# A change to a kernel

A Trainium2 kernel in raw Bass. Each change is traced through the code before it is run; then its result is given, and at the end why.

## The inputs

From the reference program:

~~~python
D_MODEL = 1024
BATCH = 1
SEQ = 256
DEPTH = 2
CONV_WIDTH = 512
CONV_GROUPS = 8
CONV_K = 3
MLA_HEADS = 8
MLA_Q_LORA = 256
MLA_KV_LORA = 128
MLA_NOPE = 64
MLA_ROPE = 32
MLA_V = 64
MLA_QK = MLA_NOPE + MLA_ROPE
ROPE_THETA = 10000.0
DIL_PATTERNS = ((128, 1), (512, 4), (2048, 16))
DIL_GROUPS = len(DIL_PATTERNS)
DIL_HEADS = 8
DIL_HEAD_DIM = 64
DIL_WIDTH = DIL_HEADS * DIL_HEAD_DIM
N_BRANCH = 3
Q_BLOCK = 128
EPS = 1e-6
SPLIT_SIZES = ((CONV_WIDTH,) * 4
               + (MLA_Q_LORA, MLA_KV_LORA, MLA_ROPE, MLA_HEADS * MLA_V)
               + (DIL_GROUPS * DIL_WIDTH,) * 3 + (DIL_WIDTH,)
               + (N_BRANCH * D_MODEL,))
SPLIT_POINTS = tuple(int(v) for v in np.cumsum(SPLIT_SIZES)[:-1])
N_IN = int(sum(SPLIT_SIZES))
DEPTH_2 = 1
CTX_LEN = 256
GRID_W = 64
HEAD_DIM = 64
GQA_HEADS = 8
GQA_KV_HEADS = 2
GQA_GROUP = GQA_HEADS // GQA_KV_HEADS
DIFF_HEADS = 4
DIFF_V_DIM = 2 * HEAD_DIM
MIX_WIDTH = GQA_HEADS * HEAD_DIM + DIFF_HEADS * DIFF_V_DIM
def setup_inputs(seed=0):
    out = dict(first_inputs(seed))
    for name, value in second_inputs(seed + 1).items():
        if name != "x":
            out[name + "_2"] = value
    return out
def setup_inputs(seed=0):
    import zlib
    import numpy as np
    out = dict(_drawn_inputs(seed))
    spreads = {}
    factors = {'conv_b': 3.55,
     'q_a_norm_g': 8.0,
     'kv_a_norm_g': 8.0,
     'mla_q_norm_g': 7.841,
     'mla_k_norm_g': 7.309,
     'dil_q_norm_g': 8.0,
     'dil_k_norm_g': 6.934,
     'g_attn_2': 4.295,
     'gqa_q_norm_2': 8.0,
     'gqa_k_norm_2': 8.0,
     'diff_subln_2': 22.935,
     'b_router_2': 42.808,
     'b_in_2': 52.11,
     'b_out_2': 64.0,
     'g_ffn_2': 7.562}
    for name, (base, spread) in spreads.items():
        noise = np.random.default_rng([zlib.crc32(name.encode()), seed]).standard_normal(out[name].shape)
        drawn = base * np.exp(spread * noise) if base else spread * noise
        out[name] = jnp.asarray(drawn.astype(out[name].dtype))
    for name, factor in factors.items():
        out[name] = (out[name] * factor).astype(out[name].dtype)
    return out
~~~

## The kernel

This version passes the check below. Parts that the changes do not touch are left out, as marked.

~~~python
from contextlib import ExitStack
import concourse.bass as bass
from concourse import mybir
F32 = mybir.dt.float32
F32R = mybir.dt.float32r
I32 = mybir.dt.int32
ALU = mybir.AluOpType
ACT = mybir.ActivationFunctionType
AX = mybir.AxisListType
P = 128
T = 256
TT = T // P
D = 1024
DC = D // P
LAYERS = 2
EPS = 1e-6
W = 512
HALF = 64
MQK, MROPE, MHEADS = 96, 32, 8
GROUPS, DHEADS = 3, 8
NEXP = 32
TOPK = 4
SLOTS = 64
MAXJOBS = 16
MASKED = -1.0e30
LRING = 2
PARTS = 3
RING = 4
# ... lines 29 to 31 left out
COL_BZ, COL_DQ, COL_DK, COL_DV, COL_CZ, COL_GATE = 2464, 2976, 4512, 6048, 7584, 8096
N_IN = 11168
# ... lines 34 to 41 stand in the diff
LATENT += [("mkv", None, (h, t)) for h in range(2) for t in range(TT)]
LONG = [("lora", ())] + [(kind, (g,)) for kind in ("dq", "dk", "dv") for g in range(GROUPS)]
LONG += [("z", (0,)), ("z", (1,))]
for n_, (kind, who) in enumerate(LONG):
# ... lines 46 to 61 left out
NU = len(UNITS)
NT = 28
# ... lines 64 to 67 left out
QUARTER = {u: 4 * i for i, (_, u) in enumerate(SPLIT)}
NQ_PREP, NQ_FILL, NQ_MERGED = QUARTER[PREP], QUARTER[FILL], QUARTER[MERGED]
# ... lines 70 to 79 stand in the diff
         if UNITS[u][0] in ("mq", "mkv") or UNITS[u][2][-1] == 0]
MEAN_OF = {u: i for i, us in enumerate(MEANS) for u in us}
# ... lines 82 to 92 left out
JOBS = [("mla", h) for h in range(0, MHEADS, 2)]
# ... lines 94 to 97 left out
for job in JOBS:
# ... lines 99 to 113 left out
BUNITS = [("ka", 0, (t,)) for t in (2, 3, 0, 1)]
# ... lines 115 to 120 left out
BADA = len(BUNITS)
BUNITS += [("ada", (7, 8, 11, 12)[n], (n,)) for n in range(4)]
BQKV = len(BUNITS)
# ... lines 124 to 145 left out
BBANK = [BANKS - 1 if x[0] == "ada" else u % BANKS for u, x in enumerate(BUNITS)]
# ... lines 147 to 155 left out
assert PARKED % 2 == 0
LAYER_PARAMS = dict(norm_g=DC, b_gate=3 * DC, conv_w=12, conv_b=4, q_a=2, kv_a=1, dil_q=3, dil_k=3,
                    mla_q=MQK, mla_k=MQK)
# ... lines 159 to 165 stand in the diff
        out[name] = (at, n)
        at += n
    return out, at
# ... lines 169 to 174 left out
def build(nc, c_in, xT, ctxT, consts, layer_params, block_params, w_in, w_uq, w_ukv, w_out_a, w_out_b, w_out_c,
          w_o, w_ada, w_qkv, w_o2, e_in, eb_in, e_out, eb_out, out, sizes=None, debug=None):
    PER = sizes or CHAINED
    with ExitStack() as ctx:
        def sb(name, shape, dt=F32):
            return ctx.enter_context(nc.sbuf_tensor(name, shape, dt))
        def sem(name):
            return ctx.enter_context(nc.semaphore(name))
        with ExitStack() as before_block:
            def early(name, shape, dt):
                return before_block.enter_context(nc.sbuf_tensor(name, shape, dt))
# ... lines 186 to 189 left out
        assert 2 * PARTS * 2 * W + DC * T <= (RING - LRING) * TILE
# ... lines 191 to 198 stand in the diff
        x = sb("x", [P, DC, T])
# ... lines 200 to 205 left out
        with ExitStack() as before_space:
            before_space.enter_context(nc.sbuf_tensor("before_latent", [P, LATENT_AT], F32))
            latent_r = before_space.enter_context(nc.sbuf_tensor("latent_r", [P, 2 * MHEADS, T], F32R))
# ... lines 209 to 215 stand in the diff
        conv = upper[:, 6144:7168].rearrange("p (c t) -> p c t", t=T)
        tanh_z = upper[:, 7168:7680]
        square = upper[:, 7680:8192]
        square2 = upper[:, 7168:8192].rearrange("p (a n) -> p a n", a=2)
        top = [0]
# ... lines 221 to 234 left out
        varx, rsx = square[:, 0:T], square[:, T:2 * T]
        stat = take(2, 16)
# ... lines 237 to 242 stand in the diff
        phase0 = top[0]
# ... lines 244 to 246 left out
        dv = take(TT, 3 * W)
# ... lines 248 to 261 left out
        squares_x = merged_x = dv.rearrange("p a b -> p (a b)")[:, 0:DC * T].rearrange("p (c t) -> p c t", t=T)
        normed_x = dkT[:, 0:DC, :]
        assert top[0] <= 20888, top[0]
        top[0] = phase0
# ... lines 266 to 271 left out
        bvarx = take(T)
# ... lines 273 to 278 left out
        sub_diag = hc[:, 4:8, :].rearrange("p c (t n) -> p (c t) n", t=TT)
# ... lines 280 to 286 stand in the diff
        va = take(4, P)
# ... lines 288 to 296 left out
        top[0] = routed
# ... lines 298 to 317 left out
        gate = take(TT, NEXP)
# ... lines 319 to 337 left out
        jt, jt2 = (space[:, jt_at + i * MAXJOBS * 96:jt_at + (i + 1) * MAXJOBS * 96].rearrange("p (a b) -> p a b", b=96)
                   for i in range(2))
        jobe = take(MAXJOBS)
        jobs_ = take(MAXJOBS)
# ... lines 342 to 344 left out
        def c_(name):
            a, n = CP[name]
            return cst[:, a:a + n]
# ... lines 348 to 351 left out
        def b_(name, i=0, n=None):
            a, m = BP[name]
            return bpar[:, a + i:a + i + (n or m)]
        ident = c_("ident")
        bank = [ctx.enter_context(nc.psum_tensor(f"bank{i}", [P, W], F32)) for i in range(BANKS)]
        score = ctx.enter_context(nc.psum_tensor("score", [P, 2 * W], F32))
        flip = ctx.enter_context(nc.psum_tensor("flip", [P, W], F32))
        mixed = ctx.enter_context(nc.psum_tensor("mixed", [P, W], F32))
# ... lines 360 to 362 left out
        ada_landed = sem("ada_landed")
        par_ready = sem("par_ready")
        c_loaded = sem("c_loaded")
# ... lines 366 to 377 left out
        unit_done = sem("unit_done")
        bank_free = [sem(f"bank_free{i}") for i in range(BANKS + 2)]
        scored = sem("scored")
        score_free = sem("score_free")
# ... lines 382 to 387 stand in the diff
        copied = sem("copied")
# ... lines 389 to 402 left out
        silu_ready = sem("silu_ready")
# ... lines 404 to 460 left out
        x_ready = sem("x_ready")
# ... lines 462 to 468 stand in the diff
            return l * sum(b == BANK[u] for b in BANK) + sum(b == BANK[u] for b in BANK[:u]) + 2
        def done(l, u):
            return (l + 1) * NU + u + 1
# ... lines 472 to 490 left out
            return NN + FIRST_ROUND[j]
# ... lines 492 to 498 stand in the diff
        F_MOE = len(BFLIPS)
        def tok_place(t, q):
            return ((flip[:, :], score[:, 0:W])[t], (score[:, W:2 * W], bank[BBANK[BQKV]][:, :])[t])[q]
# ... lines 502 to 508 left out
        def block_sync(sp):
            sp.wait_ge(mixed_free, MIXED0 + 1)
# ... lines 511 to 532 left out
            def expert(e, m, first=0):
# ... lines 534 to 558 left out
            sp.wait_ge(unit_done, bdone(NBU - 1))
# ... lines 560 to 569 left out
            with sp.If(n_jobs > 0):
                with sp.Fori(0, n_jobs) as i:
                    e = sp.value_load(jobi[0:1, bass.ds(i, 1)], min_val=0, max_val=NEXP - 1)
                    expert(e, i + NEXP)
            for i in range(DC // 2):
# ... lines 575 to 590 stand in the diff
            pe.sem_inc(mused, 4)
            pe.sem_inc(scattered, 1)
            def start(u):
                tl = BUNITS[u][1]
                before = LAYERS * 16 * NT // LRING if tl % RING < LRING else 0
                pe.wait_ge(landed[tl % RING], before + 16 * (tl // RING + 1))
                pe.wait_ge(bank_free[BBANK[u]], bfreed(u) - 1)
            def place(u):
# ... lines 599 to 605 stand in the diff
                if 0 in parts:
# ... lines 607 to 613 stand in the diff
                t = who[0]
                n = 256 if kind == "ka" else W
# ... lines 616 to 624 left out
                if 1 in parts:
                    ins.then_inc(unit_done, 1)
            def turn(u):
                r = BTURNED.index(u)
                pe.wait_ge(bqn_ready, r + 1)
                pe.wait_ge(flip_free, FLIP0 + BFLIPS.index(("turn", u)) + 1)
# ... lines 631 to 642 left out
            def mixed_out(u, part, chunks=(0, 1)):
                b, w8 = place(u)
# ... lines 645 to 696 left out
            for j in range(NBJ + 1):
# ... lines 698 to 704 left out
                if j == NGQA + 1:
                    for u in range(BADA - 4, BADA):
                        pe.wait_ge(bank_free[BBANK[u]], bfreed(u))
# ... lines 708 to 717 left out
            pe.wait_ge(score_free, score_left(S_SUB))
            for i in range(2 * DIFFS):
                ins = pe.matmul(score[:, i:i + 1], hc[:, i // TT, (i % TT) * P:(i % TT + 1) * P], ones[:, 0:1],
# ... lines 721 to 730 stand in the diff
                for i in range(4 * k, 4 * k + 4):
                    ins = pe.matmul(score[:, i * P:(i + 1) * P], ones, sub_diag[:, i, :], start=True, stop=True)
                ins.then_inc(spread_done, 1)
            def tokens(i):
                pe.wait_ge(bank_free[BBANK[BQKV + i]], bfreed(BQKV + i))
                if i == 0:
                    pe.wait_ge(wr_ready, 1)
                    pe.wait_ge(score_free, score_left(S_SUB + 1))
                    pe.wait_ge(flip_free, FLIP0 + F_MOE + 1)
                    pe.wait_ge(mixed_free, MIXED0 + M_LOGITS + 1)
                if i % 2:
                    pe.wait_ge(tok_squared, i)
                for t in range(TT):
                    for c in (2 * i, 2 * i + 1):
                        at = (c % 4) * P
                        ins = pe.transpose(tok_place(t, c // 4)[:, at:at + P], x[:, c, t * P:(t + 1) * P], ident)
                ins.then_inc(x_turned, 1)
                if i == 2:
                    pe.matmul(base_place[:, 0:NEXP], ones, wr_sum, start=True, stop=True).then_inc(base_done, 1)
# ... lines 750 to 786 left out
            def expert_in(m, hh, biased, here=False, behind=False):
# ... lines 788 to 797 left out
                for j in range(3):
# ... lines 799 to 806 left out
                    if j == 1:
                        pe.wait_ge(onehot_ready, biased)
                        for which in range(2):
                            for blk in range(2):
                                at = which * D + blk * W
# ... lines 812 to 915 left out
        def block_scalar(act):
            def stream_root(n, s):
                act.wait_ge(bvar, n)
                act.activation(brsx, bvarx, ACT.Sqrt).then_inc(broot, 1)
            for s, (dst, which) in enumerate(((h, 0), (hc, 1))):
                stream_root(s + 1, s)
                for c in range(DC):
                    act.wait_ge(bscaled, s * DC + c + 1)
                    act.activation(dst[:, c, :], dst[:, c, :], ACT.Identity,
                                   bias=mod[:, c, which:which + 1]).then_inc(bh_ready, 1)
            def evacuate_block(u):
                kind, _, who = BUNITS[u]
                b = bank[BBANK[u]]
                if kind in ("qa", "ka"):
                    n = BNORMED.index(u)
                    act.wait_ge(unit_done, bdone(u))
# ... lines 932 to 936 left out
                    act.activation(rs, var, ACT.Sqrt).then_inc(brootu, 1)
# ... lines 938 to 946 stand in the diff
                act.wait_ge(flipped, FLIP0 + BFLIPS.index(("turn", u)) + 1)
                v = flip[:, :].rearrange("p (a t) -> p a t", t=P)
                n = 2 if kind == "ka" else 4
                dst = dict(qa=qaT, ka=kaT, qb=qbT, kb=kbT)[kind][:, 0:n, t * P:(t + 1) * P]
# ... lines 951 to 959 left out
            def squares_of_job(j):
                act.wait_ge(mixed_free, MIXED0 + j + 2)
# ... lines 962 to 997 left out
            for i in range(NBU - BQKV):
                act.wait_ge(x_turned, i + 1)
                for t in range(TT):
                    half = tok_place(t, i // 2)[:, (i % 2) * T:(i % 2 + 1) * T]
# ... lines 1002 to 1060 left out
        def block_vector(dve, link, steps, base):
            def to(shape, v, axis=1):
                return v.unsqueeze(axis).broadcast_to(shape)
# ... lines 1064 to 1067 left out
            dve.tensor_reduce(lam[:, 0:2], lamt, AX.X, ALU.add).then_inc(lam_in, 1)
            DONE_ADA = LAYERS * 4 * ADAS
            link(dve.tensor_tensor(mod[:, 0:DONE_ADA, :], mod[:, 0:DONE_ADA, :],
                                   to([P, DONE_ADA, 2], b_("b_ada", 0, DONE_ADA), 2), ALU.add))
            SH1, SC1, GT1, SH2, SC2, GT2 = (DC * i for i in range(6))
            def scaled(dst, src, s):
# ... lines 1074 to 1080 stand in the diff
                link(dve.reciprocal(brsx, brsx))
                for c in range(DC):
                    dve.scalar_tensor_tensor(out=dst[:, c, :], in0=src[:, c, :], scalar=gs[:, 0, c:c + 1], in1=brsx,
# ... lines 1084 to 1087 left out
            def rotate(v, cos, sin):
# ... lines 1089 to 1091 left out
                for hf in range(2):
                    dst, other = (x_.rearrange("p a (ax n) -> p a ax n", ax=2) for x_ in (r1, v))
# ... lines 1094 to 1098 left out
            def evacuate_block(u):
                kind, _, who = BUNITS[u]
# ... lines 1101 to 1109 left out
                if kind in ("qa", "ka"):
# ... lines 1111 to 1118 left out
                    dst = q if kind == "qa" else kdup.rearrange("p a b -> p (a b)")[:, 0:P]
# ... lines 1120 to 1129 left out
                else:
                    dst = q
# ... lines 1132 to 1147 left out
            for j in range(NBJ + 1):
# ... lines 1149 to 1174 left out
                if j > 0:
                    kind, hd, t = BJOBS[j - 1]
                    dve.wait_ge(mixed_done, MIXED0 + j)
                    at = hd // 2 if kind == "gqa" else 4 + hd
                    dve.tensor_copy(mix[:, at, t * P:(t + 1) * P], mixed[:, 0:P]).then_inc(mixed_free, 1)
            dve.wait_ge(scored, SCORE0 + S_SUB + 1)
            dve.tensor_scalar(sub_var, score[:, 0:2 * DIFFS], 1.0 / P, EPS, ALU.mult, ALU.add).then_inc(score_free, 1)
            dve.wait_ge(score_free, SCORE0 + S_SUB + 2)
# ... lines 1183 to 1185 left out
            for k in range(2):
                dve.tensor_tensor(sub_diag[:, 4 * k:4 * k + 4, :], to([P, 4, P], ident),
                                  to([P, 4, P], sub_rs[:, 4 * k:4 * k + 4], 2), ALU.mult).then_inc(diag_ready, 1)
            for k in range(2):
                pair = mix[:, 4 + 2 * k:6 + 2 * k, :].rearrange("p a t -> p (a t)")
                dve.wait_ge(spread_done, k + 1)
                ins = dve.scalar_tensor_tensor(out=pair, in0=pair, scalar=b_("subln"), in1=score[:, k * W:(k + 1) * W],
# ... lines 1193 to 1200 stand in the diff
            dve.tensor_tensor(wr_shift, wr, to(wide, shift, 2), ALU.mult)
            link(dve.scalar_tensor_tensor(out=ffn_gain, in0=mod[:, SC2:SC2 + DC, 0], scalar=1.0, in1=b_("g_ffn"),
# ... lines 1203 to 1207 left out
            dve.tensor_reduce(wr_sum, wr_shift.rearrange("p c e -> p e c"), AX.X, ALU.add).then_inc(wr_ready, 1)
# ... lines 1209 to 1211 left out
            for u in range(BQKV, NBU):
                n, p = BUNITS[u][2]
                dve.wait_ge(unit_done, bdone(u))
# ... lines 1215 to 1265 left out
            def gates_of(hh, e, where):
                for t in range(TT):
                    quarters = selg[:, t, :].rearrange("p (a s) -> p a s", s=SLOTS)
                    dst = quarters[:, 0::3, :] if hh == 0 else quarters[:, 1:3, :]
# ... lines 1270 to 1282 left out
            dve.tensor_scalar(gate_half, gate, 0.5, None, ALU.mult).then_inc(gate_in, 1)
            dve.wait_ge(gate_in, 2)
            masks_of(0)
            dve.wait_ge(mixed_done, MIXED0 + M_GATE + 1)
            dve.tensor_copy(gateT[0:NEXP, :], mixed[0:NEXP, 0:T]).then_inc(mixed_free, 1)
# ... lines 1288 to 1292 left out
            while s < 96:
                dst = cand[:, k % 2, :]
                dve.tensor_copy(dst[:, 0:s], src[:, 0:s])
                link(dve.tensor_tensor(dst[:, s:96], src[:, s:96], src[:, 0:96 - s], ALU.add))
                src, s, k = dst, 2 * s, k + 1
            link(dve.tensor_copy(jobi[:, MAXJOBS:MAXJOBS + 1], src[:, 95:96]))
# ... lines 1299 to 1307 stand in the diff
                dve.wait_ge(glu_done, m + 1)
                dve.tensor_scalar(glu[:, hh, :], score[:, 0:W], GLU_LIMIT, None, ALU.min).then_inc(glu_free, 1)
# ... lines 1310 to 1318 left out
            def expert_rows(m, hh):
                dve.wait_ge(eout_done, m + 1)
                dve.tensor_copy(ys[0:HALF, hh, :], mixed[0:HALF, :])
                dve.tensor_copy(ys[HALF:P, 1 - hh, :], mixed[HALF:P, :]).then_inc(eout_free, 1)
# ... lines 1323 to 1370 left out
            dve.tensor_scalar(bvarx, score[:, 0:T], 1.0 / D, EPS, ALU.mult, ALU.add).then_inc(bvar, 1)
# ... lines 1372 to 1379 left out
        def columns(weights, a, n):
# ... lines 1381 to 1387 stand in the diff
            def slot_free(l, n):
                m = (n - LRING) % NT
                if m == NT - 1:
# ... lines 1391 to 1395 left out
                else:
                    sp.wait_ge(unit_done, done(layer, max(u for u, x_ in enumerate(UNITS) if x_[1] == m)))
                sp.sem_inc(asked, 1)
            def tile(l, n, dst, src):
                slot_free(l, n)
                sp.dma_start(dst, src).then_inc(landed[n % LRING], 16)
            def slot(n):
                return ring[:, n % LRING, :].rearrange("p (c n) -> p c n", c=DC)
            for l in range(LAYERS):
# ... lines 1405 to 1439 left out
                sp.sem_inc(landed[(NT - 1) % LRING], 16)
            if debug == "layers":
                for b in range(BANKS):
                    sp.wait_ge(bank_free[b], LAYERS * PER_BANK + 1)
# ... lines 1444 to 1448 left out
        def _(pe):
            pe.sem_inc(unit_done, NU)
            pe.sem_inc(quarter_used, NUSED)
            def bank_left(l, u):
# ... lines 1453 to 1463 stand in the diff
                    for c in range(2):
                        ins = pe.matmul(b[:, 0:384], cT[:, c, t * P:(t + 1) * P],
                                        w_uq_sb[:, c, half * 384:(half + 1) * 384], start=c == 0, stop=c == 1)
                elif kind == "mkv":
                    half, t = who
# ... lines 1469 to 1539 left out
            def scores(l, j, step):
                pe.wait_ge(score_free, l * NS + FIRST_STEP[j] + step + 2)
                job = JOBS[j]
# ... lines 1543 to 1559 left out
            def values(l, j):
                job = JOBS[j]
# ... lines 1562 to 1565 left out
                for r, blocks in enumerate(ROUNDS[j]):
# ... lines 1567 to 1574 left out
                    for i, (w, c) in enumerate(blocks):
                        half = slice(HALF * w, HALF * w + HALF)
# ... lines 1577 to 1587 left out
                    if r == len(ROUNDS[j]) - 1:
                        ins.then_inc(mixed_done, 1)
                    if r == 0 and j + 1 < NJ and len(STEPS[j + 1]) == 2:
                        scores(l, j + 1, 1)
            def sums(l, pieces):
                for i in pieces:
                    if i == 0:
# ... lines 1595 to 1601 stand in the diff
            sums(0, range(2))
            for l in range(LAYERS):
                sums(l, range(2, 4))
                if l == 0:
                    pe.wait_ge(silu_ready, 1)
# ... lines 1607 to 1616 left out
                        unit(l, u)
                pe.wait_ge(flip_free, l * NTR + NN + 1)
# ... lines 1619 to 1624 stand in the diff
                    if j > 0:
                        values(l, j - 1)
                    while taken[0] < sum(QUARTERS[:j + 1]):
                        fill(l)
                    if j == 0:
# ... lines 1630 to 1638 stand in the diff
                    for q in range(4):
                        quarter(l, u, q)
                        if u == NU - 2 and q == 1:
# ... lines 1642 to 1644 left out
                block_tensor(pe)
        @block.scalar
# ... lines 1647 to 1653 stand in the diff
                act.activation(square[:, 0:width], src, ACT.Square).then_inc(squares, 1)
            def squares_of_both(l, u, width):
                act.wait_ge(squares_used, l * NG + MEAN_OF[u] + 1)
                act.wait_ge(unit_done, done(l, u))
                act.activation(square2[:, 0, 0:width], bank_of(u)[:, 0:width], ACT.Square)
                act.wait_ge(unit_done, done(l, u + 1))
# ... lines 1660 to 1663 left out
            def unflip(l, n):
                kind, _, who = UNITS[NORMED[n]]
# ... lines 1666 to 1673 left out
                elif kind in ("dq", "dk"):
                    g = who[0]
                    dst = (dqT if kind == "dq" else dkT)[:, 4 * g:4 * g + 4, cols]
                    ins = act.activation(dst, v[:, 0:4, :], ACT.Copy,
                                         scale=l_("dil_q" if kind == "dq" else "dil_k", g, 1))
                else:
                    half = who[0]
                    dst = (mqT if kind == "mq" else mkT)[0:MQK, 4 * half:4 * half + 4, cols]
# ... lines 1682 to 1684 left out
            def evacuate(l, u):
                kind, _, who = UNITS[u]
                b = bank_of(u)
# ... lines 1688 to 1696 stand in the diff
                    squares_of(l, u, mc.rearrange("p a b -> p (a b)"), 384)
                    root(l, u)
# ... lines 1699 to 1704 left out
                act.wait_ge(unit_done, done(l, u))
# ... lines 1706 to 1708 left out
                elif kind == "dv":
                    g, t = who
                    act.activation(dv[:, t, g * W:(g + 1) * W], b[:, :], ACT.Copy).then_inc(free_of(u), 1)
                elif kind in ("z", "az"):
                    z = ZUNITS.index(u)
                    if z:
                        act.wait_ge(free_of(ZUNITS[z - 1]), freed(l, ZUNITS[z - 1]))
# ... lines 1716 to 1852 left out
        def _(dve):
            steps = [0]
            base = [0]
            def link(ins):
                steps[0] += 1
                ins.then_inc(chain, 1)
                dve.wait_ge(chain, base[0] + steps[0])
            dve.memset(ones, 1.0).then_inc(ones_ready, 1)
            for s in (score_free, mixed_free, squares_used, *bank_free):
                dve.sem_inc(s, 1)
            link(dve.memset(up[:, :, 0:2], 0.0))
# ... lines 1864 to 1872 stand in the diff
                dve.tensor_scalar(l_("dil_q"), l_("dil_q"), HALF ** -0.5, None, ALU.mult)
# ... lines 1874 to 1896 left out
            def gained_tables():
                dve.wait_ge(bpar_loaded, 32)
                for kind, name in (("qa", "gqa_q"), ("ka", "gqa_k")):
                    cos, sin = gained[kind]
                    g = b_(name)
                    dve.tensor_tensor(cos, c_("cosx").rearrange("p (t n) -> p t n", t=TT),
                                      g.unsqueeze(1).broadcast_to([P, TT, HALF]), ALU.mult)
                    for hf in range(2):
                        dst, src = (x_.rearrange("p t (ax n) -> p t ax n", ax=2)[:, :, :, 16 * hf:16 * hf + 16]
# ... lines 1906 to 1912 left out
            def normalize(l, u):
                kind, _, who = UNITS[u]
# ... lines 1915 to 1918 left out
                if kind == "mkv":
                    half = who[0]
# ... lines 1921 to 1949 left out
                if kind == "lora":
                    link(dve.tensor_copy(kpe[:, t, :], b[:, 384:416]))
                    link(dve.tensor_scalar(q[:, 0:256], b[:, 0:256], rs[:, r:r + 1], None, ALU.mult))
                    dve.tensor_scalar(q[:, 256:384], b[:, 256:384], rs[:, r + 1:r + 2], None,
                                      ALU.mult).then_inc(free_of(u), 1)
                    dve.wait_ge(free_of(u), freed(l, u))
                    dve.sem_inc(qn_ready, 1)
                elif kind in ("dq", "dk"):
                    link(dve.tensor_tensor(heads(q, HALF), heads(b[:, :], HALF),
                                           rs[:, r:r + 8].unsqueeze(2).broadcast_to([P, 8, HALF]), ALU.mult))
                    dve.sem_inc(free_of(u), 1)
                    dve.sem_inc(qn_ready, 1)
                else:
# ... lines 1963 to 1965 left out
                    if kind == "mq":
                        dve.sem_inc(free_of(u), 1)
                    g = l_("mla_q" if kind == "mq" else "mla_k").unsqueeze(1).broadcast_to([P, 4, MQK])
                    link(dve.tensor_tensor(qh, qh, g, ALU.mult))
                    cs = c_("cosm")[:, t * 32:(t + 1) * 32].rearrange("p (a two n) -> p a two n", a=1, two=2)
                    sn = c_("sinm")[:, t * 32:(t + 1) * 32].rearrange("p (a two n) -> p a two n", a=1, two=2)
                    rotate(qh[:, :, HALF:MQK].rearrange("p a (two n) -> p a two n", two=2), cs, sn,
# ... lines 1973 to 1982 stand in the diff
                p = who[0] if kind == "merge" else who[-1]
                pair = slice(2 * p, 2 * p + 2)
                both = heads(b[:, :], T)
                if kind in ("z", "az"):
                    dve.wait_ge(z_tanh, l * len(ZUNITS) + ZUNITS.index(u) + 1)
                else:
                    dve.wait_ge(unit_done, done(l, u))
# ... lines 1990 to 1994 left out
                elif kind == "ax":
                    dve.wait_ge(free_of(u - 2), freed(l, u - 2))
# ... lines 1997 to 2010 left out
                elif kind == "merge":
# ... lines 2012 to 2014 left out
                    dst = total if br == 0 else heads(mtmp, T)
# ... lines 2016 to 2041 left out
            def mask(l, j, step):
                job = JOBS[j]
# ... lines 2044 to 2087 left out
            def gated(l, j):
                job = JOBS[j]
                dve.wait_ge(mixed_done, l * NM + j + 2)
# ... lines 2091 to 2093 left out
                dst = y[:, job[1] // 2, cols]
                dve.scalar_tensor_tensor(out=dst, in0=mixed[:, 0:n], scalar=0.5, in1=dst,
                                         op0=ALU.mult, op1=ALU.mult).then_inc(mixed_free, 1)
            for l in range(LAYERS):
                base[0] = l * PER["layer"] + start
# ... lines 2099 to 2105 stand in the diff
                    for c in (2 * n, 2 * n + 1):
# ... lines 2107 to 2116 left out
                for j in range(NJ + 1):
# ... lines 2118 to 2125 left out
                    if j > 0:
# ... lines 2127 to 2134 stand in the diff
                        convolve(l, j - 3)
# ... lines 2136 to 2138 left out
                dve.wait_ge(free_of(FILL - 1), freed(l, FILL - 1))
                dve.wait_ge(free_of(FILL - 2), freed(l, FILL - 2))
# ... lines 2141 to 2149 left out
def constants():
# ... lines 2151 to 2166 left out
    inv = 10000.0 ** (-np.arange(16, dtype=np.float32) / 16)
    axes = np.stack([tok // 64, tok % 64], axis=2)
    ang = axes[:, :, :, None] * inv.astype(np.float32)
# ... lines 2170 to 2178 stand in the diff
    import numpy as np
    def f(name):
# ... lines 2181 to 2236 left out
~~~

## The check

Each version is built for the chip and then run in the instruction-level simulator with its race detector on. The run must end, and the outputs must be finite and agree with the reference within bounds. A version can fail by a data race, a semaphore race, a deadlock, NaN or inf, wrong values, a read of memory that it has not written, or a refusal by the build. The simulator fills memory that was never written with NaN and refuses most reads of bytes that still belong to an earlier tile.

## Change 1, to the kernel above

~~~diff
--- before.py
+++ after.py
@@ -34,8 +34,9 @@
 LORA = 416
 N_QKV = 2304
 ADAS = 4
-ADA_AFTER = {1: 1, 3: 2, 5: 3, 7: 4, 9: 5, 10: 6, 11: 7}
-ADA_LOAD = {2: 1, 4: 2, 6: 3, 8: 4, 10: 5, 12: 6, 13: 7}
+STACK = 2 * ADAS
+ADA_AFTER = {1: 1, 3: 2, 5: 3, 6: 4, 8: 5, 9: 6, 10: 7}
+ADA_LOAD = {2: 1, 4: 2, 6: 3, 8: 4, 9: 5, 11: 6, 12: 7}
 UNITS = [("ada", None, (0,))]
 HEAD = len(UNITS)
 LATENT = [("mq", None, (h, t)) for h in range(2) for t in range(TT)]
@@ -70,10 +71,12 @@
 assert NQ % PARTS == 0
 NUSED = 3 * (NQ - NQ_MERGED + NQ_FILL) // 4
 BANKS = 4
-SHORT = [u for u, x in enumerate(UNITS) if x[0] in ("ada", "mq", "mkv")]
-BANK = [BANKS + (SHORT.index(u) + 1) % 2 if u in SHORT else (u - sum(v < u for v in SHORT)) % BANKS for u in range(NU)]
-PER_BANK = (NU - len(SHORT)) // BANKS
-assert (NU - len(SHORT)) % BANKS == 0 and len(SHORT) % 2 == 0 and NT % LRING == 0
+SHORT = [u for u, x in enumerate(UNITS) if x[0] in ("mq", "mkv")]
+ROWS = [u for u, x in enumerate(UNITS) if x[0] == "ada"]
+BANK = [BANKS + (SHORT.index(u) + 1) % 2 if u in SHORT else BANKS + 2 if u in ROWS else
+        (u - sum(v < u for v in SHORT + ROWS)) % BANKS for u in range(NU)]
+PER_BANK = (NU - len(SHORT + ROWS)) // BANKS
+assert (NU - len(SHORT + ROWS)) % BANKS == 0 and len(SHORT) % 2 == 0 and NT % LRING == 0
 NORMED = [u for u, x in enumerate(UNITS) if x[0] in ("lora", "dq", "mq", "mkv", "dk")]
 NN = len(NORMED)
 MEANS = [[u] if UNITS[u][0] in ("mq", "mkv") else [u, u + 1] for u in NORMED
@@ -159,7 +162,7 @@
 BLOCK_PARAMS = dict(b_ada=48, g_attn=DC, g_ffn=DC, g_final=DC, subln=1, gqa_q=HALF,
                     gqa_k=HALF, lam=4 * HALF, b_router=NEXP, w_router=DC * NEXP, slide=7 * 16 + P, low=DC)
 CONSTS = dict(ident=P, cosm=2 * 32, sinm=2 * 32, mask=384, dist=GROUPS * 384, iota=2 * P,
-              cosx=2 * 64, sinx=2 * 64, before=P, pick=2, expert=3 * NEXP, start=3 * NEXP, job=MAXJOBS)
+              cosx=2 * 64, sinx=2 * 64, before=P, pick=2 * STACK, expert=3 * NEXP, start=3, job=MAXJOBS)
 def places(widths):
     at, out = 0, {}
     for name, n in widths.items():
@@ -191,8 +194,9 @@
         ring = sb("ring", [P, MRING, TILE])
         cst = sb("cst", [P, NCP])
         ones = sb("ones", [P, P])[:]
-        cvec = sb("cvec", [P, DC, 2])
-        silu = sb("silu", [P, DC, 32])
+        SILU_AT = 2 * STACK - 2
+        silu = sb("silu", [P, DC * 32 + SILU_AT])
+        silu_cols = silu[:, SILU_AT:SILU_AT + DC * 32].rearrange("p (c n) -> p c n", n=32)[:, :, 0:2]
         mod = sb("mod", [P, 48, 2])
         par = sb("par", [P, LAYERS * NLP])
         layer_now = [0]
@@ -209,7 +213,7 @@
         space = sb("space", [P, 20888])
         upper = ring[:, RING:MRING, :].rearrange("p s n -> p (s n)")
         gates = upper[:, 0:3 * DC * T].rearrange("p (c t) -> p c t", t=T)
-        modrow = upper[:, 0:4 * W].rearrange("p (a n) -> p a n", n=W)
+        modrow = upper[:, 0:T]
         w_uq_sb = upper[:, 4 * W:4 * W + 2 * 768].rearrange("p (c n) -> p c n", c=2)
         w_ukv_sb = upper[:, 4 * W + 2 * 768:4 * W + 2 * 768 + D]
         ada_sb = upper[:, 4608:4608 + DC * T].rearrange("p (c n) -> p c n", c=DC)
@@ -237,6 +241,7 @@
         pair_probs = take(3 * 768)
         probs = pair_probs[:, 0:2 * 1024].rearrange("p (a n) -> p a n", a=2)
         turned = take(2, W)
+        cvec = turned[:, 0, 0:2 * DC].rearrange("p (c b) -> p c b", b=2)
         rope = probs[:, 0, :].rearrange("p (a n) -> p a n", a=2)
         mc = probs[:, 0, P:P + 4 * MQK].rearrange("p (a n) -> p a n", a=4)
         cT = probs[:, 1, 0:3 * T].rearrange("p (a n) -> p a n", a=3)
@@ -280,7 +285,7 @@
         top_qa = top[0]
         qaT = take(4, T)
         kaT = take(2, 2 * T)
-        bmodrow = space[:, top_qa:top[0]].rearrange("p (a n) -> p a n", n=W)
+        bmodrow = space[:, top_qa:top_qa + W]
         qbT = take(4, T)
         kbT = take(4, 2 * T)
         ctx_squares = kbT.rearrange("p a t -> p (a t)").rearrange("p (c t) -> p c t", t=T)
@@ -382,6 +387,7 @@
         flipped = sem("flipped")
         flip_free = sem("flip_free")
         mixed_done = sem("mixed_done")
+        rows_ready = sem("rows_ready")
         mixed_free = sem("mixed_free")
         squares = sem("squares")
         squares_used = sem("squares_used")
@@ -462,7 +468,7 @@
         final_ready = sem("final_ready")
         block = ctx.enter_context(nc.Block())
         def bank_of(u):
-            return bank[BANK[u]] if BANK[u] < BANKS else (mixed, score[:, W:2 * W])[BANK[u] - BANKS]
+            return bank[BANK[u]] if BANK[u] < BANKS else (mixed, score[:, W:2 * W], score[:, T:2 * T])[BANK[u] - BANKS]
         def free_of(u):
             return bank_free[BANK[u]]
         def freed(l, u):
@@ -492,7 +498,8 @@
         def bdone(u):
             return (LAYERS + 1) * NU + u + 1
         def bfreed(u):
-            return LAYERS * PER_BANK + sum(b == BBANK[u] for b in BBANK[:u]) + 2
+            return LAYERS * PER_BANK + sum(b == BBANK[u] for v, b in enumerate(BBANK[:u])
+                                           if not BADA <= v < BQKV - 1) + 2
         SCORE0, FLIP0, MIXED0 = LAYERS * NS, LAYERS * NTR, LAYERS * NM
         S_JOBS, S_SUB = 2, 2 + NBJ
         S_FINAL = S_SUB + 1
@@ -575,16 +582,19 @@
                 sp.wait_ge(final_ready, i + 1)
                 sp.dma_start(out[:, 2 * i:2 * i + 2, :], h[:, 2 * i:2 * i + 2, :]).then_inc(stored, 16)
             sp.wait_ge(stored, 16 * (DC // 2))
-        def ada_rows(pe, b, w8, parts):
+        def ada_rows(pe, b, w8, parts, place, places_all):
             for k in parts:
                 for g in range(4):
                     c = 4 * k + g
-                    ins = pe.matmul(b[32 * g:32 * g + 32, :], silu[:, c, :], w8[:, c, :], start=k == 0, stop=k == 1,
+                    at = 32 * c + SILU_AT - 2 * place
+                    ins = pe.matmul(b[32 * g:32 * g + 32, :], silu[:, at:at + 32], w8[:, c, :],
+                                    start=place == 0 and k == 0, stop=place == places_all - 1 and k == 1,
                                     tile_position=(0, 32 * g))
             return ins
-        def pick(pe, rows_, at):
-            for m in range(4):
-                ins = pe.matmul(mixed[:, at + 2 * m:at + 2 * m + 2], rows_[:, m * P:(m + 1) * P], c_("pick"),
+        def pick(pe, rows_, places_all):
+            n = 2 * places_all
+            for m in range(rows_.shape[1] // P):
+                ins = pe.matmul(mixed[:, m * n:(m + 1) * n], rows_[:, m * P:(m + 1) * P], c_("pick")[:, 0:n],
                                 start=True, stop=True)
             return ins
         def block_tensor(pe):
@@ -599,7 +609,7 @@
                 return bank[BBANK[u]], ring[:, BUNITS[u][1] % RING, :].rearrange("p (c n) -> p c n", c=DC)
             pe.wait_ge(bsquared, 1)
             for c in range(DC):
-                ins = pe.matmul(score[:, W:W + T], ones, ctx_squares[:, c, :], start=c == 0, stop=c == DC - 1)
+                ins = pe.matmul(score[:, 0:T], ones, ctx_squares[:, c, :], start=c == 0, stop=c == DC - 1)
             ins.then_inc(scored, 1)
             def project(u, parts=(0, 1)):
                 kind, _, who = BUNITS[u]
@@ -607,7 +617,7 @@
                     start(u)
                 b, w8 = place(u)
                 if kind == "ada":
-                    ins = ada_rows(pe, b, w8, parts)
+                    ins = ada_rows(pe, b, w8, parts, who[0], 4)
                     if 1 in parts:
                         ins.then_inc(unit_done, 1)
                     return
@@ -721,10 +731,8 @@
                                 start=True, stop=True)
             ins.then_inc(scored, 1)
             pe.wait_ge(mixed_free, MIXED0 + M_ADA + 1)
-            for n in range(4):
-                pe.wait_ge(bank_free[BBANK[BADA + n]], bfreed(BADA + n))
-                ins = pick(pe, bmodrow[:, n, :], 8 * n)
-            ins.then_inc(mixed_done, 1)
+            pe.wait_ge(bank_free[BBANK[BQKV - 1]], bfreed(BQKV - 1))
+            pick(pe, bmodrow, 4).then_inc(mixed_done, 1)
             pe.wait_ge(score_free, score_left(S_SUB + 1))
             for k in range(2):
                 pe.wait_ge(diag_ready, k + 1)
@@ -938,9 +946,9 @@
                 elif kind == "vb":
                     act.wait_ge(unit_done, bdone(u))
                     act.activation(vb[:, who[0], :], b[:, :], ACT.Copy).then_inc(bank_free[BBANK[u]], 1)
-                elif kind == "ada":
+                elif kind == "ada" and u == BQKV - 1:
                     act.wait_ge(unit_done, bdone(u))
-                    act.activation(bmodrow[:, who[0], :], b[:, :], ACT.Copy).then_inc(bank_free[BBANK[u]], 1)
+                    act.activation(bmodrow, b[:, :], ACT.Copy).then_inc(bank_free[BBANK[u]], 1)
             def unturn(u):
                 kind, _, who = BUNITS[u]
                 t = who[0]
@@ -1074,7 +1082,8 @@
                 link(dve.scalar_tensor_tensor(out=gs[:, 0, :], in0=mod[:, SC1:SC1 + DC, s], scalar=1.0,
                                               in1=b_("g_attn"), op0=ALU.add, op1=ALU.mult))
                 dve.wait_ge(scored, SCORE0 + s + 1)
-                dve.tensor_scalar(bvarx, score[:, s * W:s * W + T], 1.0 / D, EPS, ALU.mult, ALU.add).then_inc(score_free, 1)
+                at = (1 - s) * W
+                dve.tensor_scalar(bvarx, score[:, at:at + T], 1.0 / D, EPS, ALU.mult, ALU.add).then_inc(score_free, 1)
                 dve.wait_ge(score_free, SCORE0 + s + 2)
                 dve.sem_inc(bvar, 1)
                 dve.wait_ge(broot, s + 1)
@@ -1193,8 +1202,10 @@
                                                op0=ALU.mult, op1=ALU.mult)
             ins.then_inc(mix_ready, 1)
             dve.wait_ge(mixed_done, MIXED0 + M_ADA + 1)
-            dve.tensor_tensor(mod[:, DONE_ADA:48, :], mixed[:, 0:32].rearrange("p (c b) -> p c b", b=2),
-                              to([P, 16, 2], b_("b_ada", DONE_ADA, 16), 2), ALU.add).then_inc(mixed_free, 1)
+            dve.tensor_tensor(mod[:, DONE_ADA:48, :].rearrange("p (s m) b -> p s m b", m=4),
+                              mixed[:, 0:32].rearrange("p (m s b) -> p s m b", m=4, b=2),
+                              to([P, 4, 4, 2], b_("b_ada", DONE_ADA, 16).rearrange("p (s m) -> p s m", m=4), 3),
+                              ALU.add).then_inc(mixed_free, 1)
             dve.wait_ge(mixed_free, MIXED0 + M_ADA + 2)
             wr = b_("w_router").rearrange("p (c e) -> p c e", c=DC)
             wide, shift = [P, DC, NEXP], mod[:, SH2:SH2 + DC, 0]
@@ -1299,9 +1310,12 @@
             link(dve.tensor_tensor(cand0, cand0, src, ALU.mult))
             jshape = [P, MAXJOBS, 96]
             link(dve.tensor_tensor(jt, to(jshape, cand0), to(jshape, c_("job"), 2), ALU.is_equal))
-            for name, dst in (("expert", jobe), ("start", jobs_)):
-                link(dve.tensor_tensor(jt2, jt, to(jshape, c_(name)), ALU.mult))
-                link(dve.tensor_reduce(dst, jt2, AX.X, ALU.add))
+            link(dve.tensor_tensor(jt2, jt, to(jshape, c_("expert")), ALU.mult))
+            link(dve.tensor_reduce(jobe, jt2, AX.X, ALU.add))
+            by_third = "p j (b e) -> p j b e"
+            link(dve.tensor_tensor(jt2.rearrange(by_third, b=3), jt.rearrange(by_third, b=3),
+                                   to([P, MAXJOBS, 3, NEXP], to([P, MAXJOBS, 3], c_("start")), 3), ALU.mult))
+            link(dve.tensor_reduce(jobs_, jt2, AX.X, ALU.add))
             link(dve.tensor_copy(jobi[:, 0:MAXJOBS], jobe))
             dve.sem_inc(table_ready, 1)
             def activate(m, hh):
@@ -1381,7 +1395,7 @@
             return weights[:, a:a + n].rearrange("(c p) n -> p c n", p=P)
         @block.sync
         def _(sp):
-            sp.dma_start(cvec[:].rearrange("p c b -> p (c b)"), c_in).then_inc(c_loaded, 16)
+            sp.dma_start(turned[:, 0, 0:2 * DC], c_in).then_inc(c_loaded, 16)
             for half in range(2):
                 sp.dma_start(x[:, 4 * half:4 * half + 4, :], xT[:, 4 * half:4 * half + 4, :]).then_inc(x_loaded[half], 16)
             sp.dma_start(par[:, :], layer_params.rearrange("p a n -> p (a n)")).then_inc(par_loaded, 16)
@@ -1453,11 +1467,12 @@
                 pe.wait_ge(free_of(u), freed(l, u) - 1)
             def unit(l, u):
                 kind, tl, who = UNITS[u]
-                bank_left(l, u)
                 b = bank_of(u)
+                if kind != "ada":
+                    bank_left(l, u)
                 if kind == "ada":
                     pe.wait_ge(ada_landed, l * (32 * ADAS) + 16 * (who[0] + 1))
-                    ins = ada_rows(pe, b[:, 0:T], ada_sb, (0, 1))
+                    ins = ada_rows(pe, b, ada_sb, (0, 1), who[0], STACK)
                 elif kind == "mq":
                     half, t = who
                     pe.wait_ge(uq_loaded, l * 32 + 32)
@@ -1595,7 +1610,7 @@
                         pe.wait_ge(score_free, l * NS + 1)
                     pe.wait_ge(squared, l * 4 + i + 1)
                     for c in (2 * i, 2 * i + 1):
-                        ins = pe.matmul(score[:, 0:T], ones, squares_x[:, c, :], start=c == 0, stop=c == DC - 1)
+                        ins = pe.matmul(score[:, W:W + T], ones, squares_x[:, c, :], start=c == 0, stop=c == DC - 1)
                     if i == 3:
                         ins.then_inc(scored, 1)
             pe.wait_ge(ones_ready, 1)
@@ -1619,6 +1634,7 @@
                 taken[0] = 0
                 last = max(u for u in range(PREP) if BANK[u] == BANKS + 1)
                 pe.wait_ge(free_of(last), freed(l, last))
+                pe.wait_ge(rows_ready, l + 1)
                 for j in range(NJ + 1):
                     if j < NJ:
                         scores(l, j, 0)
@@ -1630,9 +1646,7 @@
                         last = max(u for u in range(PREP) if BANK[u] == BANKS)
                         pe.wait_ge(free_of(last), freed(l, last))
                         pe.wait_ge(mixed_free, l * NM + 1)
-                        for n in range(ADAS):
-                            ins = pick(pe, modrow[:, n, :], 8 * n)
-                        ins.then_inc(mixed_done, 1)
+                        pick(pe, modrow, STACK).then_inc(mixed_done, 1)
                 for u in range(FILL, MERGED):
                     unit(l, u)
                 for u in range(MERGED, NU, 2):
@@ -1647,7 +1661,7 @@
         def _(act):
             act.wait_ge(c_loaded, 16)
             act.sem_inc(flip_free, 1)
-            act.activation(tanh_z[:, 0:2 * DC], cvec[:].rearrange("p c b -> p (c b)"), ACT.Tanh,
+            act.activation(tanh_z[:, 0:2 * DC], turned[:, 0, 0:2 * DC], ACT.Tanh,
                            scale=0.5).then_inc(ctanh, 1)
             def squares_of(l, u, src, width):
                 act.wait_ge(squares_used, l * NG + MEAN_OF[u] + 1)
@@ -1688,9 +1702,9 @@
                 if kind in ("merge", "out", "ac", "ax", "ab"):
                     return
                 if kind == "ada":
-                    act.wait_ge(unit_done, done(l, u))
-                    half = slice(T * (who[0] % 2), T * (who[0] % 2) + T)
-                    act.activation(modrow[:, who[0] // 2, half], b[:, 0:T], ACT.Copy).then_inc(free_of(u), 1)
+                    if who[0] == STACK - 1:
+                        act.wait_ge(unit_done, done(l, u))
+                        act.activation(modrow, b, ACT.Copy).then_inc(rows_ready, 1)
                     return
                 if kind == "mkv":
                     act.wait_ge(copied, l * 4 + [x for x in range(NU) if UNITS[x][0] == "mkv"].index(u) + 1)
@@ -1864,9 +1878,9 @@
             link(dve.memset(var, 1.0))
             link(dve.memset(silu[:], 0.0))
             dve.wait_ge(ctanh, 1)
-            link(dve.scalar_tensor_tensor(out=silu[:, :, 0:2], in0=tanh_z[:, 0:2 * DC].rearrange("p (c b) -> p c b", b=2),
-                                          scalar=1.0, in1=cvec[:], op0=ALU.add, op1=ALU.mult))
-            dve.tensor_scalar(silu[:, :, 0:2], silu[:, :, 0:2], 0.5, None, ALU.mult).then_inc(silu_ready, 1)
+            link(dve.scalar_tensor_tensor(out=silu_cols, in0=tanh_z[:, 0:2 * DC].rearrange("p (c b) -> p c b", b=2),
+                                          scalar=1.0, in1=cvec, op0=ALU.add, op1=ALU.mult))
+            dve.tensor_scalar(silu_cols, silu_cols, 0.5, None, ALU.mult).then_inc(silu_ready, 1)
             dve.wait_ge(par_loaded, 16)
             for l in range(LAYERS):
                 layer_now[0] = l
@@ -1973,10 +1987,10 @@
                            MROPE).then_inc(qn_ready, 1)
             def evacuate(l, u):
                 kind, _, who = UNITS[u]
+                if kind in ("dv", "gate", "ada"):
+                    return
                 b = bank_of(u)
                 free = free_of(u)
-                if kind in ("dv", "gate", "ada"):
-                    return
                 if u in NORMED:
                     normalize(l, u)
                     return
@@ -2099,7 +2113,7 @@
                 steps[0] = 0
                 layer_now[0] = l
                 dve.wait_ge(scored, l * NS + 1)
-                dve.tensor_scalar(varx, score[:, 0:T], 1.0 / D, EPS, ALU.mult, ALU.add).then_inc(score_free, 1)
+                dve.tensor_scalar(varx, score[:, W:W + T], 1.0 / D, EPS, ALU.mult, ALU.add).then_inc(score_free, 1)
                 dve.wait_ge(rsx_ready, l + 1)
                 link(dve.reciprocal(rsx, rsx))
                 for n in range(4):
@@ -2127,8 +2141,9 @@
                         gated(l, j - 1)
                     else:
                         dve.wait_ge(mixed_done, l * NM + 1)
-                        dve.tensor_copy(mod[:, bass.ds(l * 4 * ADAS, 4 * ADAS), :],
-                                        mixed[:, 0:8 * ADAS].rearrange("p (c b) -> p c b", b=2)).then_inc(mixed_free, 1)
+                        dve.tensor_copy(mod[:, l * 4 * ADAS:(l + 1) * 4 * ADAS, :].rearrange("p (s m) b -> p s m b", m=2),
+                                        mixed[:, 0:8 * ADAS].rearrange("p (m s b) -> p s m b", m=2, b=2)
+                                        ).then_inc(mixed_free, 1)
                     if j in (7, 10):
                         low_branch(l, 0 if j == 7 else 1, 1 if j == 7 else 0)
                     if j in (3, 4):
@@ -2170,9 +2185,9 @@
     out["cosx"] = np.stack([np.cos(ang), np.cos(ang)], axis=3)
     out["sinx"] = np.stack([-np.sin(ang), np.sin(ang)], axis=3)
     out["before"] = (p[:, None] < p[None, :])
-    out["pick"] = p[:, None] % 32 == np.arange(2)[None, :]
+    out["pick"] = p[:, None] % 32 == np.arange(2 * STACK)[None, :]
     out["expert"] = np.broadcast_to(np.tile(np.arange(NEXP), 3), (P, 96))
-    out["start"] = np.broadcast_to(np.repeat(np.arange(1, 4) * SLOTS, NEXP), (P, 96))
+    out["start"] = np.broadcast_to(np.arange(1, 4) * SLOTS, (P, 3))
     out["job"] = np.broadcast_to(np.arange(1, MAXJOBS + 1), (P, MAXJOBS))
     return np.concatenate([out[k].reshape(P, -1).astype(np.float32) for k in CONSTS], axis=1)
 def arrange(inputs):
~~~

### Trace

1. Hunks in order.
 - `ADA_AFTER`/`ADA_LOAD` rekeyed; `STACK` = 8.
 - `SHORT` loses the ada units, which become `ROWS` with `BANK` = 6.
 - `CONSTS`: pick 16 wide, start 3 wide.
 - `silu` flattened to 270 columns; `modrow` 256 columns; `cvec` moved into `turned`; `bmodrow` 512 columns.
 - `rows_ready` added; `bank_of` gets `score[:, T:2T]`; `bfreed` skips three ada units.
 - `ada_rows` and `pick` stack rows in PSUM.
 - The layer sums move to `score[:, W:W+T]`, the ctx sums to `score[:, 0:T]`; DVE reads follow.
 - ACT evacuates only the last ada unit; mod unpacking permuted; job table uses a 3-wide start; constants follow.

2. Unit placement. The eight ada units leave `SHORT`, so it holds 4 mq + 4 mkv = 8, four per bank, and the parity assert holds. For the long units the subtracted count is still over the same 16 kinds, so their banks and `PER_BANK` keep their values. `freed` counts from `BANK`, so banks 4 and 5 each advance 4 per layer consistently.

3. Does anything index `bank_free[6]`, when the list has `BANKS + 2` = 6 entries? `unit` calls `bank_left` only if `kind != "ada"`. DVE `evacuate` now returns before `free = free_of(u)`. ACT's ada branch no longer calls `free_of`. The two `last = max(...)` lines select banks 5 and 4. No printed caller reaches index 6.

4. Load order. New pairs after→load are 1→2, 3→4, 5→6, 6→8, 8→9, 9→11, 10→12. Could a load sit behind a tile that needs a unit behind the ada? With `LRING` = 2, tile n needs only tile n-2 consumed, so an offset of at most 2 leaves the ada unit out of the wait; the old table also had offset 2 (10→12, 11→13). The consuming code is left out; these pairs show no cycle.

5. Silu windows. Data for chunk c stands at columns 32c+14 and 32c+15. For place s the window starts at 32c+14-2s, so the data is at rows 2s and 2s+1. s=0,c=7: 238 to 270, exactly the width. s=3,c=0: 8 to 40, data at 6,7; the next chunk begins at 46. s=7,c=0: 0 to 32, data at 14,15. No window takes in a neighbour. All other columns come from `memset(silu[:], 0.0)`, which is linked before the writes through `silu_cols`.

6. Layer accumulation. `start=place == 0 and k == 0` occurs once in each quadrant g. The Trainium skill (PSUM) says such a start clears the bits of the whole 2 KiB bank over the written quadrants. Does another start hit score columns 0 to 511 between places 0 and 7? Sums went to W:W+T, bank 1 of score. Short units use `mixed` or W:2W. `scores` comes after `rows_ready`. Nothing clears the open group, and stop at place 7,k=1 precedes the read.

7. Who protects bank 0 at layer 1, now that `bank_left` is gone? `sums` at i=0 waits `score_free >= NS+1`, meaning every DVE read of layer 0 scores, before PE reaches unit 0 of layer 1. The prior rows copy is covered by `rows_ready >= 1`. The ACT copy of bank 0 after place 7 is followed on PE by `pe.wait_ge(rows_ready, l + 1)` before `scores`. This closes both the overwrite and the PSUM collision for the scores' reads and the rows copy.

8. Sums in bank 1. DVE reads `varx` from W:W+T; could an mq unit in that bank start meanwhile? An mq needs `cT`, which comes through lora from the normalized x; DVE produces that only after `rsx_ready`, itself downstream of the varx read. Scores wait for l*NS+2, which includes this read. Ada unit 0 runs next to that read, but in the other bank. Before layer 1 sums, the short units of bank 5 have passed `free_of(last)`.

9. First block sums. `sums(LAYERS, ...)` fills W:W+T, and s=0 reads at (1-0)*W = 512. Ctx fills 0:T, and s=1 reads at 0. They match. Bank 0's scores were released by the same `score_free` wait. The final sums keep their own 0:T reader, outside the diff.

10. Layer pick. Two chunks, n=16: output column 16m+2s+b sums partitions p%32 = 2s+b over four quadrants. DVE views 32 columns as (m s b), 2·8·2, and writes mod index 16l+2s+m. A unit covers 256 columns, two chunks, so 2s+m is the true chunk. `modrow` is fully written: all 128 partitions of the PSUM rows receive values, zeros beyond row 15. Reading it is ordered by `rows_ready`.

11. Block rows. Four units share bank 3; with c3 earlier users, each ada start waits LAYERS*PER_BANK+c3+1, since the first three adas are excluded from the count. The last one raises it to +c3+2, which equals `bfreed(BQKV-1)`; the next bank-3 unit counts one ada, so its start needs exactly that. The four adas are consecutive in `BUNITS` and `unit_done` follows that order, and no other bank-3 unit enters the group. `bmodrow` uses the first 512 columns of the former region, written later than before; no new reader is overwritten.

12. Block pick: four chunks, n=8, column 8m+2s+b; mod index 32+4s+m, bias index 4s+m broadcast on axis 3 to [P,4,4,2]. Three free dimensions: `gained_tables` views `p t ax n` with sliced n are of the same rank. The input is one PSUM tensor, legal for VectorE.

13. `cvec` in `turned`. SP writes `turned[:, 0, 0:16]`; ACT reads after `c_loaded`; DVE after `ctanh`, which implies it. Could a later writer of `turned` overtake? The DVE read is linked before any layer work, and layer activity by PE and ACT on normalized data descends from later DVE instructions. `turned` lies before `phase0`, apart from `squares_x`. Its users are partly left out; the printed lines show no early one.

14. Job table: value (b+1)*64 at index 32b+e equals the old repeat. Views [P,16,3,32] against [P,16,3] broadcast on axis 3 agree, and `jobs_` sums the same products. Constants are concatenated in `CONSTS` order with widths 16 and 3 matching the arrays. Memory: cvec -64 bytes, silu +56, constants -316; it shrinks.

15. Weighing. No fault was found on printed lines. The riskiest access is the long-open accumulation in `score[:, T:2T]`; against the sums, the scores' reads and the rows copy it is closed by moving the sums to bank 1 and by `pe.wait_ge(rows_ready, l + 1)` together with `score_free` in `sums`. The remaining doubt is the unseen use of `ADA_AFTER`/`ADA_LOAD` and of `turned`. The forecast is a pass.

Verdict before the run: it passes the check (chance of passing: 87 in 100).

### Result

The version passed the check. It also gave the right result on a Trainium2 chip.

## Why change 1 passed

A near version failed with a data race:

~~~text
PsumBankConflict: PSUM bank conflict (core 0): PE WRITE(score) and the earlier DVE READ(score) both use PSUM bank 4, partitions 0-31, and nothing orders them: the earlier instruction is DVE instruction #11 and engine PE is only synchronized with DVE instructions through #6.
Prior Instruction I-10139 : DVE TensorScalarPtr wait:S[scored]>=1 out=[dt.float32@ring_set+24064:[[24576, 128], [1, 256]]] in=[dt.float32@score_set:[[1024, 128], [1, 256]], 0.0009765625, 0.000001] op0=AluOpType.mult reverse0=False op1=AluOpType.add reverse1=False apply_transpose=False is_tensor_scalar_addr=False is_scalar_tensor_tensor=False is_tensor_tensor_scan=False negate_second_output=False  update:S[score_free]++1
[cut]
~~~

From that version to this one:

~~~diff
--- before.py
+++ after.py
@@ -610,5 +610,5 @@
             pe.wait_ge(bsquared, 1)
             for c in range(DC):
-                ins = pe.matmul(score[:, W:W + T], ones, ctx_squares[:, c, :], start=c == 0, stop=c == DC - 1)
+                ins = pe.matmul(score[:, 0:T], ones, ctx_squares[:, c, :], start=c == 0, stop=c == DC - 1)
             ins.then_inc(scored, 1)
             def project(u, parts=(0, 1)):
@@ -1083,5 +1083,6 @@
                                               in1=b_("g_attn"), op0=ALU.add, op1=ALU.mult))
                 dve.wait_ge(scored, SCORE0 + s + 1)
-                dve.tensor_scalar(bvarx, score[:, s * W:s * W + T], 1.0 / D, EPS, ALU.mult, ALU.add).then_inc(score_free, 1)
+                at = (1 - s) * W
+                dve.tensor_scalar(bvarx, score[:, at:at + T], 1.0 / D, EPS, ALU.mult, ALU.add).then_inc(score_free, 1)
                 dve.wait_ge(score_free, SCORE0 + s + 2)
                 dve.sem_inc(bvar, 1)
@@ -1610,5 +1611,5 @@
                     pe.wait_ge(squared, l * 4 + i + 1)
                     for c in (2 * i, 2 * i + 1):
-                        ins = pe.matmul(score[:, 0:T], ones, squares_x[:, c, :], start=c == 0, stop=c == DC - 1)
+                        ins = pe.matmul(score[:, W:W + T], ones, squares_x[:, c, :], start=c == 0, stop=c == DC - 1)
                     if i == 3:
                         ins.then_inc(scored, 1)
@@ -2113,5 +2114,5 @@
                 layer_now[0] = l
                 dve.wait_ge(scored, l * NS + 1)
-                dve.tensor_scalar(varx, score[:, 0:T], 1.0 / D, EPS, ALU.mult, ALU.add).then_inc(score_free, 1)
+                dve.tensor_scalar(varx, score[:, W:W + T], 1.0 / D, EPS, ALU.mult, ALU.add).then_inc(score_free, 1)
                 dve.wait_ge(rsx_ready, l + 1)
                 link(dve.reciprocal(rsx, rsx))
~~~

The most fragile place is the accumulation in `score[:, T:2*T]`. `unit` skips `bank_left` for ada units, so nothing there makes PE wait for DVE's read of the norm sums before unit 0.

In the near version those sums stood in `score[:, 0:T]`, in the same bank as the rows. The message's DVE read writes ring offset 24064, which is `varx` (`square[:, 0:T]`: 16384 + 7680), waits `scored` >= 1 and reads 256 columns of `score` from column 0. PE was synchronized with DVE only through #6, while the read is #11. The PE writer is likely `ada_rows` of unit 0 with g = 0: it writes partitions 0-31, but the message does not name the instruction.

The passing version computes the sums in `score[:, W:W + T]` and reads `varx` there, so the pair uses different banks. The swapped `at = (1 - s) * W` matches the moved block sums. Reuse stays ordered: `pe.wait_ge(score_free, l * NS + 1)` covers DVE's reads of layer 0's scores, and `pe.wait_ge(rows_ready, l + 1)` holds the scores behind ACT's copy.

The deciding rule is in the message (same bank and partitions, unordered) and in the Trainium skill's PSUM page: two engines must not access one bank and quadrant at once, even at different columns.

The trace in hindsight. The forecast was right. Step 8 decided it ("but in the other bank"), with steps 6 and 7 for the group's clear and its reuse; these are the real risks, and the near version's failure confirms the one of step 8, the DVE read beside ada unit 0; it does not test the other two. Recounts agree: windows 238 to 270, 8 to 40 and 0 to 32; eight short units, four per bank; block adas waiting at c3 + 1; constants down 79 columns, or 316 bytes. Among the steps resting on left-out lines: 4 (meaning of the `ADA_AFTER` and `ADA_LOAD` keys), 8 (the chain to `cT`), 9 (the call that fills the first block sums), 11 (projection order in the block) and 13 (other users of `turned`). The simulator pass settles those doubts for the simulator; the chip gave the right result separately.

To carry over. When a change moves a PSUM accumulation into a bank that another engine reads and drops its bank wait, check every reader of that whole bank in the written partitions, even at disjoint columns, for an ordering wait before the first matmul.
